# A change to a kernel

A Trainium2 kernel in raw Bass. Each change is traced through the code before it is run; then its result is given, and at the end why.

## The inputs

From the reference program:

~~~python
D_MODEL = 1024
BATCH = 1
SEQ = 256
DEPTH = 2
MEM_LEN = 256
DA_HEADS = 8
DA_HEAD_DIM = 64
DA_V_DIM = 2 * DA_HEAD_DIM
DA_WIDTH = DA_HEADS * DA_V_DIM
QK_WIDTH = DA_HEADS * 2 * DA_HEAD_DIM
LAMBDA_INIT_SCALE = 0.1
CONV_WIDTH = 512
CONV_K = 3
MEM_HEADS = 4
MEM_HEAD_DIM = 128
MEM_WIDTH = MEM_HEADS * MEM_HEAD_DIM
N_BRANCH = 3
ROPE_THETA = 10000.0
Q_BLOCK = 128
N_EXPERTS = 16
N_GROUPS = 4
EXPERTS_PER_GROUP = N_EXPERTS // N_GROUPS
TOP_K = 2
D_FF_EXPERT = 512
EXPERT_BLOCK = 128
LN_EPS = 1e-5
RMS_EPS = 1e-5
DEEPNORM_ALPHA = (2 * DEPTH) ** 0.25
DEEPNORM_BETA = (8 * DEPTH) ** -0.25
IN_SIZES = (QK_WIDTH, QK_WIDTH, DA_WIDTH, CONV_WIDTH, CONV_WIDTH, CONV_WIDTH, MEM_WIDTH, N_BRANCH * D_MODEL)
IN_COLS = sum(IN_SIZES)
IN_SPLITS = tuple(sum(IN_SIZES[:i + 1]) for i in range(len(IN_SIZES) - 1))
CTX_LEN = 256
GRID_W = 64
HEAD_DIM = 64
A_Q_HEADS = 6
A_KV_HEADS = 2
F_GROUPS = 4
F_GROUP_CH = 64
C_Q_HEADS = 6
C_KV_HEADS = 2
WINDOW = 128
NORM_EPS = 1e-6
def setup_inputs(seed=0):
    out = dict(first_inputs(seed))
    for name, value in second_inputs(seed + 1).items():
        if name != "x":
            out[name + "_2"] = value
    return out
def setup_inputs(seed=0):
    import zlib
    import numpy as np
    out = dict(_drawn_inputs(seed))
    spreads = {}
    factors = {'mem': 3.428,
     'lambda_q1': 8.0,
     'lambda_k1': 2.909,
     'lambda_q2': 6.58,
     'lambda_k2': 6.841,
     'diff_subln_g': 8.0,
     'w_mem_kv': 3.347,
     'w_br_mem': 3.481,
     'router_bias': 8.0,
     'b_ada_2': 3.621,
     'g_mix_2': 4.895,
     'q_norm_2': 8.0,
     'k_norm_2': 8.0,
     'sink_2': 8.0}
    for name, (base, spread) in spreads.items():
        noise = np.random.default_rng([zlib.crc32(name.encode()), seed]).standard_normal(out[name].shape)
        drawn = base * np.exp(spread * noise) if base else spread * noise
        out[name] = __import__('jax').numpy.asarray(drawn.astype(out[name].dtype))
    for name, factor in factors.items():
        out[name] = (out[name] * factor).astype(out[name].dtype)
    return out
~~~

## The kernel

This version passes the check below. Parts that the changes do not touch are left out, as marked.

~~~python
from contextlib import ExitStack, contextmanager
import math
import concourse.bass as bass
from concourse import mybir
ALU = mybir.AluOpType
ACT = mybir.ActivationFunctionType
F32 = mybir.dt.float32
I32 = mybir.dt.int32
AX_X = mybir.AxisListType.X
P = 128
D = 1024
DC = D // P
# ... lines 13 to 18 left out
CC = CONV // P
# ... lines 20 to 32 left out
KH = DC // 2
DOWN_PLACES = ((2, 0, 1, 5), (2, 1, 5, 0))
X_BANKS, CTX_TURN_BANKS = ((7, 0), (3, 2)), ((7, 6), (3, 2))
# ... lines 36 to 39 left out
UNIT_SLOTS = [[i if i is None else (TILES1[0] * l + i) % 6 for i in UNIT_AT[l]] for l in range(DEPTH)]
LATE_SLOTS = [(2, 0, 1, 3, 4, 5)[i % 6] for i in range(3 + 2 + FU2 + 6)]
# ... lines 42 to 72 left out
class Counts:
    def __init__(self, engine):
        self.engine, self.k, self.loops = engine, {}, []
# ... lines 76 to 81 left out
    def next(self, name, n=1):
        self.k[name] = self.k.get(name, 0) + n
        return self.value(name)
    @contextmanager
    def loop(self, eng, n, name):
        key = f"{self.engine} {name}"
        steps = LOOP_STEPS.get(key, {})
        before = dict(self.k)
        with eng.Fori(0, n) as i:
            self.loops.append((i, steps))
            yield i
            self.loops.pop()
# ... lines 94 to 99 left out
def build(nc, a, out):
    ctx = ExitStack()
    with ctx:
# ... lines 103 to 114 left out
        s_loaded = [sem(f"slot{i}_loaded") for i in range(RING)]
        s_free = sem("slots_free")
        s_full = {"act": sem("psum_full_for_act"), "dve": sem("psum_full_for_dve")}
# ... lines 118 to 159 left out
        s_first = sem("first_product_copied")
# ... lines 161 to 186 left out
        ring = sb("ring", [P, RING, TILE])
# ... lines 188 to 193 left out
        before = sb("before", [P, P])
# ... lines 195 to 225 left out
        def view(start, *shape):
# ... lines 227 to 232 left out
            elif len(shape) == 3:
# ... lines 234 to 291 left out
        late_rows = view(6144, TC, D)
# ... lines 293 to 314 left out
        down_rows = [ff[:, 4 * i:4 * i + 4, 0:T] for i in range(2 * TC)]
# ... lines 316 to 328 left out
        bank = [banks[:, i, :] for i in range(8)]
# ... lines 330 to 332 left out
        def row_parts(ap):
            return ap.rearrange("p (q t) -> p q t", t=T)
# ... lines 335 to 337 left out
        def _(sp):
# ... lines 339 to 346 left out
            def tile(src, slot=None, start=0):
                s = at[0] % RING if slot is None else slot
# ... lines 349 to 352 left out
            for l in range(DEPTH):
# ... lines 354 to 387 left out
                if l == DEPTH - 1:
                    sp.wait_ge(s_ctx, 1)
                    for tc in range(TC):
                        sp.dma_start(XR[:, tc, :, T:2 * T], row_parts(a["ctx_2"][tc * P:tc * P + P, :])) \
# ... lines 392 to 428 left out
            late = list(LATE_SLOTS)
            for c in range(3):
                tile(a["w_in_2"][3 + c], late.pop(0))
            for c in range(2):
                tile(a["w_out_2"][2 + c], late.pop(0))
            for u in range(FU2):
                tile(a["w_ffn_2"][FU2 + u], late.pop(0))
            for b, (c0, kh) in enumerate(DOWN_BLOCKS):
                for half in range(2):
                    tile(a["w_down_late"][2 * b + half][:, 0:2 * kh * 512], late.pop(0))
# ... lines 439 to 479 left out
        def pairs2(l):
            us = []
            for kind in (0, 1):
                for hp in range(3):
                    for qb in range(TC):
                        us.append((kind, hp, qb, 0, 4))
                    if tokens2(l) > T:
                        for qb in range(TC, 2 * TC):
                            us.append((kind, hp, qb, TC, 2))
# ... lines 489 to 498 left out
        def _(pe):
# ... lines 500 to 504 left out
            def mm(out, weights, moving, start, stop, more=False):
                ins = nc.tensor.matmul(out, weights, moving, start=start, stop=stop)
                if unsent[0] and (more or not stop):
                    ins.then_inc(s_free, unsent[0])
                    unsent[0] = 0
                return ins
# ... lines 511 to 514 left out
            def free(b):
                if b in last:
                    pe.wait_ge(*last.pop(b))
# ... lines 518 to 533 left out
            def next_tile(slot=None):
                s = at[0] % RING if slot is None else slot
                at[0] += 1
                pe.wait_ge(s_loaded[s], C.next(f"loaded{s}", 16))
                return s
            def used(n=1):
                unsent[0] += n
            def slot(s, k, n):
                return ring[:, s, 0:k * n].rearrange("p (k n) -> p k n", k=k)
            def feature_product(w, chunk, src, nt, who, kc=DC, normed=False, turned=False):
                b = ring_bank(who)
                for k in range(kc):
                    if normed:
                        pe.wait_ge(s_norm, C.next("norm"))
                    if turned:
                        row_chunk(k)
# ... lines 550 to 560 left out
            def tile_features(src, nt, who, kc=DC, width=512, fresh=False):
                s = next_tile()
                for c in range(width // P):
                    if fresh and c == 0:
                        fresh_product(slot(s, kc, width))
                    else:
                        feature_product(slot(s, kc, width), c, src, nt, who, kc)
                used()
            def unit(src, sums, summed=0, between=None, last_but_one=None, kh=KH, width=512):
                if kh == KH:
                    wa, wb = (slot(next_tile(), DC, 512) for half in range(2))
                else:
                    w_ = slot(next_tile(), CC, D)
                    wa, wb = w_[:, :, 0:512], w_[:, :, 512:D]
                lo, hi, first, second = slice(0, kh), slice(kh, 2 * kh), slice(0, P), slice(P, T)
                n = C.next("unit_read", 6) - 6
                def product(b, rows, w):
                    free(b)
                    for c in range(0, 512, width):
                        for k in range(kh):
                            ins = mm(bank[b][:, c:c + width], rows[:, k, :], w[:, k, c:c + width],
                                     start=(k == 0), stop=(k == kh - 1), more=(c + width < 512))
                    return ins
# ... lines 584 to 588 left out
                product(0, src[:, lo, first], wa[:, lo, :]).then_inc(s_full["act"], 1)
                last[0] = (s_first, C.next("first"))
                handed(product(1, src[:, hi, first], wa[:, hi, :]), 1, 1)
# ... lines 592 to 595 left out
                handed(product(3, sums[:, 3 * kh:4 * kh, :], wb[:, hi, :]), 3, 4)
                tile_sum_ready()
                handed(product(5, sums[:, 0:kh, :], wa[:, lo, :]), 5, 5)
                tile_sum_ready()
                handed(product(2, sums[:, 2 * kh:3 * kh, :], wb[:, lo, :]), 2, 3)
                tile_sum_ready()
                handed(product(6, sums[:, 1 * kh:2 * kh, :], wb[:, hi, :]), 6, 2)
# ... lines 603 to 605 left out
                handed(product(4, src[:, hi, second], wa[:, hi, :]), 4, 6)
                used(2 if kh == KH else 1)
            def token_blocks(src):
                w = slot(next_tile(), CC, D)
# ... lines 610 to 683 left out
            def row_chunk(k):
# ... lines 685 to 688 left out
            def rows_turned(row, banks_):
                by_vector, by_act = banks_
                pe.wait_ge(s_late_rows_v, C.next("late_rows_v"))
                free(by_vector)
                for j in range(4):
                    ins = nc.tensor.transpose(bank[by_vector][:, j * P:j * P + P],
                                              row[:, 2 + j // 2, (j % 2) * P:(j % 2) * P + P], ident[:])
                ins.then_inc(s_full["dve"], 1)
                last[by_vector] = (s_late_norm_v, C.next("late_norm_v", KH))
                pe.wait_ge(s_late_rows_a, C.next("late_rows_a"))
                free(by_act)
                for j in range(4):
                    ins = nc.tensor.transpose(bank[by_act][:, j * P:j * P + P],
                                              row[:, j // 2, (j % 2) * P:(j % 2) * P + P], ident[:])
                ins.then_inc(s_full["act"], 1)
                last[by_act] = (s_late_norm_a, C.next("late_norm_a", KH))
            def expert_pair(pr, take, done):
# ... lines 706 to 715 left out
                for b, i in ((0, 0), (1, 2)):
                    free(b)
                    w = [slot(take(i + e), DC, FF1) for e in range(2)]
# ... lines 719 to 731 left out
                w = [slot(take(4 + e), FF1 // P, D) for e in range(2)]
# ... lines 733 to 748 left out
                pe.wait_ge(*last.pop(0))
                all_read()
            def expert_pairs():
                xg_copied, yex_copied = [], []
                def gather(pr):
# ... lines 754 to 761 left out
                    xg_copied.append((last[3], last[2]))
# ... lines 763 to 785 left out
                for pr in range(PAIRS):
# ... lines 787 to 790 left out
                    for b in (0, 1):
                        free(b)
                        w = [slot(next_tile(), DC, FF1) for e in range(2)]
# ... lines 794 to 817 left out
                    w = [slot(next_tile(), FF1 // P, D) for e in range(2)]
# ... lines 819 to 827 left out
                    yex_copied.append(last[6])
                def last_scatter():
                    scatter(PAIRS - 1)
                    pe.wait_ge(*last.pop(0))
                return more, last_scatter
            in2 = [slot(c, DC, 512) for c in range(3)]
            def context_chunk(n):
                if n % 4 == 0:
                    next_tile(n // 4)
# ... lines 837 to 862 left out
            for half in range(2):
                pe.wait_ge(*x_copied[half])
                if half:
                    next_tile()
                for c, b in enumerate(FIRST_BANKS):
                    for k in range(4 * half, 4 * half + 4):
                        ins = mm(bank[b][:, 0:T], slot(0, DC, 512)[:, k, c * P:c * P + P], X[:, k, 0:T],
# ... lines 870 to 887 left out
            for l in range(DEPTH):
# ... lines 889 to 915 left out
                def partial_sums(t):
                    w = slot(next_tile(), DC, 512)
# ... lines 918 to 935 left out
                for s in range(len(UNITS1) + 3):
# ... lines 937 to 968 left out
                    if 0 <= s - 3 < len(UNITS1):
                        what, h, n = UNITS1[s - 3]
                        pe.wait_ge(*copied.pop(s - 3))
# ... lines 972 to 991 left out
                unit(oT, o_sums, summed=ROWS_SUMMED[l] + 5 - l, last_but_one=lambda: turned.append(turned_merged(0, 0)))
                w = []
                for tc in range(TC):
                    for t in range(2):
                        if tc == 0:
                            w.append(slot(next_tile(), DC, 512))
                        if tc == 0 and t == 1:
                            turned.append(turned_merged(1, 1))
                            turned.append(turned_merged(1, 0))
                        b = ring_bank("dve")
                        for k in range(DC):
                            if tc + t == 0 and k == 0:
                                pe.wait_ge(*turned[0])
                            if tc + t == 0 and k == 2:
                                turned.append(turned_merged(0, 1))
# ... lines 1007 to 1026 left out
                w_fill = slot(next_tile(), DC, 512)
                def filler(f, k0, k1):
# ... lines 1029 to 1043 left out
                filler(0, 0, 4)
# ... lines 1045 to 1050 left out
                filler(0, 4, DC)
# ... lines 1052 to 1065 left out
                filler(1, 0, DC)
# ... lines 1067 to 1069 left out
                begun = (dict(C.k), dict(last), unsent[0])
# ... lines 1071 to 1074 left out
                with pe.Else():
                    C.k, unsent[0] = dict(begun[0]), begun[2]
                    last.clear()
                    last.update(begun[1])
# ... lines 1079 to 1096 left out
                else:
                    w = slot(next_tile(), DC, 512)
# ... lines 1099 to 1110 left out
            next_tile(0)
            pe.wait_ge(s_tables2, 64)
            def row_unit(weights, tokens, sums, kh, lo_ready=None, hi_ready=None, sums_ready=None, each_used=None,
                         after_second=None, after_fourth=None, after_fifth=None):
# ... lines 1115 to 1117 left out
                lo, hi = slice(0, kh), slice(kh, 2 * kh)
                n = C.next("unit_read", 6) - 6
                def product(b, rows, w, ready=None):
                    free(b)
                    for tc in range(TC):
                        for k in range(kh):
                            if ready and tc == 0:
                                ready(k)
                            ins = mm(bank[b][:, tc * T:tc * T + T], rows[:, k, tc * P:tc * P + P], w[:, k, :],
                                     start=(k == 0), stop=(k == kh - 1))
                    return ins
# ... lines 1129 to 1133 left out
                product(0, x_[:, lo, :], ll, lo_ready).then_inc(s_full["act"], 1)
                last[0] = (s_first, C.next("first"))
                handed(product(1, x_[:, hi, :], hl, hi_ready), 1, 1)
                if after_second:
                    after_second()
                if sums_ready:
                    sums_ready()
                handed(product(2, t4, hh), 2, 4)
# ... lines 1142 to 1144 left out
                handed(product(3, c_[:, lo, :], ll), 3, 3)
# ... lines 1146 to 1148 left out
                handed(product(4, t2, hh), 4, 2)
# ... lines 1150 to 1152 left out
                handed(product(5, t1, lh), 5, 5)
# ... lines 1154 to 1157 left out
                handed(product(6, c_[:, hi, :], hl), 6, 6)
                used()
            def mix_units(out_of, fourier_out):
# ... lines 1161 to 1167 left out
                        pe.wait_ge(*out_of[1])
                for u in range(2):
                    w = slot(next_tile(3 + u), DC, 512)
                    quarters = (w[:, 0:KH, 0:T], w[:, KH:DC, 0:T], w[:, KH:DC, T:2 * T], w[:, 0:KH, T:2 * T])
                    row_unit(quarters, h2, (o_t1, o_t2, o_t4), KH, lo_ready=heads if u == 0 else None,
                             hi_ready=other_heads if u == 0 else None,
                             sums_ready=(lambda: pe.wait_ge(s_tsum, C.next("tsum"))) if u == 0 else None)
                for tc in range(TC):
                    rows_turned(mix_rows[tc], X_BANKS[tc])
            def down_units():
                for u, places in enumerate(DOWN_PLACES):
                    def quarter(s_):
                        start = down_late if s_ == 5 else 0
                        return ring[:, s_, start:start + FK2 * T].rearrange("p (k n) -> p k n", k=FK2)
                    def sums_ready():
                        next_tile(places[2])
                        next_tile(places[3])
                        if u == 0:
                            pe.wait_ge(s_tsum, C.next("tsum", FU2 - FU2 // 2))
                    def turned():
                        for tc in range(TC):
                            rows_turned(down_rows[tc], X_BANKS[tc])
                    if u == 0:
                        pe.wait_ge(s_ff_half, 2 * FU2 - 1)
                    next_tile(places[0])
                    row_unit([quarter(s_) for s_ in places], ff, (ff_t1, ff_t2, ff_t4), FK2,
                             hi_ready=lambda k: k == 0 and next_tile(places[1]), sums_ready=sums_ready, each_used=used,
                             after_second=(lambda: gain_row(down_diag[:, 0:8, :], (6, 7))) if u == 0 else None,
                             after_fourth=(lambda: gain_row(down_diag[:, 8:16, :], (6, 7))) if u == 0 else None,
                             after_fifth=turned if u else None)
# ... lines 1198 to 1204 stand in the diff
                            for k in range(KH):
                                if each and c == 0:
                                    each(k)
                                ins = mm(bank[b][:, c * T:c * T + T], weights[:, k, c * P:c * P + P], tokens[:, k, :],
                                         start=(k == 0), stop=(k == KH - 1))
# ... lines 1210 to 1222 stand in the diff
                        pe.wait_ge(s_tsum, C.next("tsum"))
                    full(gate_up(6, sum3, hc[:, 0:KH, :]), 6, "dve")
                    full(gate_up(4, w[:, 0:KH, 2 * P:4 * P], h_t1), 4, "dve")
                    if u:
                        full(gate_up(1, w[:, KH:DC, 0:2 * P], hx[:, KH:DC, :]), 1, "dve")
                    if u == 0:
                        pe.wait_ge(s_tsum, C.next("tsum"))
                    full(gate_up(3, w[:, KH:DC, 2 * P:4 * P], h_t4), 3, "dve")
                    pe.wait_ge(s_wsum, C.next("wsum"))
                    full(gate_up(2, sum4, hc[:, KH:DC, :]), 2, "dve")
                    used()
            def hidden_turned(u, tc):
                pe.wait_ge(s_late_hid, 2 * u + tc + 1)
                free(7)
                for j in range(LATE_UNITS[u][2]):
                    ins = nc.tensor.transpose(bank[7][:, j * P:j * P + P], late_hid[tc][:, j * P:j * P + P], ident[:])
# ... lines 1239 to 1245 stand in the diff
                    if begins:
                        free(b)
                    for k in range(kh):
                        if ready:
                            ready(k)
                        ins = mm(bank[b][:, 0:width], rows[:, k, :], w[:, k, :], start=(begins and k == 0),
                                 stop=(ends and k == kh - 1))
                    return ins
                def handed(ins, b, nth):
                    if ends:
                        ins.then_inc(s_full["dve"], 1)
# ... lines 1257 to 1264 stand in the diff
                    ins.then_inc(s_late_part, 1)
                if after_first:
                    after_first()
                handed(product(1, src[:, hi, first], wa[:, hi, :], hi_ready), 1, 1)
                if after_second:
                    after_second()
                pe.wait_ge(s_row_sums, summed)
                ins = product(3, sums[:, 3 * kh:4 * kh, :], wb[:, hi, :])
                handed(ins, 3, 3)
                if not ends:
                    ins.then_inc(s_late_part, 1)
                if after_third:
                    after_third()
                tile_sums(1)
                handed(product(5, sums[:, 0:kh, :], wa[:, lo, :]), 5, 5)
                tile_sums(2)
                handed(product(6, sums[:, kh:2 * kh, :], wb[:, hi, :]), 6, 2)
                handed(product(2, sums[:, 2 * kh:3 * kh, :], wb[:, lo, :]), 2, 4)
                tile_sums(1)
                handed(product(4, src[:, hi, second], wa[:, hi, :]), 4, 6)
            def late_tail(out_of, fourier_out):
                rows = h2[:, :, 0:T]
                def heads(k):
                    if k == 0:
                        pe.wait_ge(*out_of[0])
                    if k == 3:
                        pe.wait_ge(*fourier_out[0])
                def other_heads(k):
                    if k == 1:
                        pe.wait_ge(*out_of[1])
                wa, wb = (slot(next_tile(late.pop(0)), DC, 512) for half in range(2))
# ... lines 1296 to 1303 stand in the diff
                    else:
                        wb = ring[:, s, DC * width:2 * DC * width].rearrange("p (k n) -> p k n", k=DC)
# ... lines 1306 to 1315 stand in the diff
                    used(2 if width == 512 else 1)
                u = len(LATE_UNITS) - 1
                for b, (c0, kh) in enumerate(DOWN_BLOCKS):
                    wa, wb = (slot(next_tile(late.pop(0)), 2 * kh, 512) for half in range(2))
                    pe.wait_ge(s_late_ff, (4, 8, 12)[b])
                    late_unit(late_ff[:, c0:c0 + 2 * kh, :], ff_sums[b], wa, wb, kh, 512, ROWS_SUMMED1 + 3 + b, begins=(b == 0),
                              ends=(b == 2), after_first=(lambda: hidden_turned(u, 0)) if b == 0 else None,
                              after_second=(lambda: hidden_turned(u, 1)) if b == 0 else None)
                    used(2)
                release()
            late = list(LATE_SLOTS)
            for l in range(DEPTH):
                nt = tokens2(l)
                evicted = {}
                def turned_values(kind):
                    pe.wait_ge(*evicted[V_AT[kind]])
                    transposes([pj[:, V_AT[kind], k * P:k * P + P] for k in range(4)], ring_bank("act"), "act")
                for t in range(3):
                    w = slot(next_tile(late.pop(0)), DC, 512) if l else in2[t]
                    for c in range(4):
                        n = 4 * t + c
                        if l and n == 3:
                            for tc in range(TC):
                                rows_turned(down_rows[TC + tc], CTX_TURN_BANKS[tc])
                        feature_product(w, c, h2, proj_tokens(l, n) if l else T, "act", normed=(n + l == 0),
                                        turned=(l > 0 and n in (0, 3)))
                        evicted[n] = last[(turn["act"] - 1) % 2]
                        if l == DEPTH - 1 and n in (8, 9):
                            gain_row(gate_diag[n - 8], (0, 1))
                        if n == 4:
# ... lines 1346 to 1387 left out
                for s in range(len(units) + 3):
# ... lines 1389 to 1411 left out
                    elif s == len(units):
# ... lines 1413 to 1427 left out
                    if 0 <= s - 3 < len(units):
                        kind, hp, qb, k0, n = units[s - 3]
                        b = HEADS_OUT[s % 2]
                        pe.wait_ge(*copied.pop(s - 3))
# ... lines 1432 to 1448 left out
        def _(act):
# ... lines 1450 to 1454 left out
            rows.append((stackA, 96, 8, a["g_final_2"].rearrange("(c p) -> c p", p=P)))
            rows.append((stackB, 0, 96, a["b_ada_2"].rearrange("l (c p) -> (l c) p", p=P)))
            rows.append((stackC, 0, 24, a["conv_w"].rearrange("l t (c p) -> (l t c) p", p=P)))
            rows.append((stackC, 24, 2, a["diff_subln_g"]))
            rows.append((stackC, 26, 8, a["c_2"].rearrange("a (c p) -> (a c) p", p=P)))
            rows.append((stackC, 34, 8, a["c_ctx_2"].rearrange("(c p) -> c p", p=P)))
# ... lines 1461 to 1508 left out
            def first_product():
                act.wait_ge(s_full["act"], C.next("full_act"))
                n = C.next("unit", 6)
                if n > 6:
                    act.wait_ge(s_unit_read, n - 10)
                nc.scalar.copy(unit_first, bank[0][:]).then_inc(s_first, 1)
# ... lines 1515 to 1577 left out
            for l in range(DEPTH):
# ... lines 1579 to 1589 left out
                first_product()
# ... lines 1591 to 1594 left out
                first_product()
                branch_gates()
                first_product()
                if l == 0:
                    first_product()
# ... lines 1600 to 1624 left out
                first_product()
# ... lines 1626 to 1628 left out
                first_product()
                branch_gates()
                first_product()
# ... lines 1632 to 1699 left out
            def row_first_copied(w=512):
                act.wait_ge(s_full["act"], C.next("full_act"))
                act.wait_ge(s_unit_read, C.next("unit", 6) - 10)
                nc.scalar.copy(first_p[:, 0:w], bank[0][:, 0:w]).then_inc(s_first, 1)
            def rows_normed(j, rows):
                act.wait_ge(s_late_rows, C.next("late_rows"))
                for tc in range(TC):
                    fn(rows[TC * j + tc], XR[:, tc, :, j * T:j * T + T], ACT.Square, accum_out=moments[:, tc, 0:1])
                act.drain()
                fn(rstd[:].unsqueeze(2), moments[:, :, 0:1], ACT.Sqrt, scale=1.0 / D,
                   bias=tiny[:, 62:63]).then_inc(s_late_root, 1)
                act.wait_ge(s_late_rstd, C.next("late_rstd"))
                for tc in range(TC):
                    fn(rows[TC * j + tc][:, 0:2, :], XR[:, tc, 0:2, j * T:j * T + T], ACT.Copy,
                       scale=rstd[:, tc:tc + 1]).then_inc(s_late_rows_a, 1)
            def row_chunks(j, banks_, l, shift):
                for tc in range(TC):
                    act.wait_ge(s_full["act"], C.next("full_act"))
                    b, t0 = banks_[tc][1], j * T + tc * P
                    for c in range(DC // 2):
                        fn(h2[:, c, t0:t0 + P], bank[b][:, c * P:c * P + P], ACT.Identity, scale=gmod[:, c, j:j + 1],
                           bias=ada[:, l, shift + c, j:j + 1]).then_inc(s_late_norm_a, 1)
            def seven_products():
                def first_copied():
                    act.wait_ge(s_full["act"], C.next("full_act"))
                    nc.scalar.copy(first_p, bank[0][:]).then_inc(s_first, 1)
# ... lines 1726 to 1728 left out
                rows_normed(0, mix_rows)
                row_chunks(0, X_BANKS, 0, 24)
                rows_normed(1, mix_rows)
                first_copied()
                row_chunks(1, CTX_TURN_BANKS, 0, 24)
# ... lines 1734 to 1755 left out
                rows_normed(0, down_rows)
                row_chunks(0, X_BANKS, 1, 0)
                rows_normed(1, down_rows)
            def late_tail():
                def row_root(tc):
                    act.wait_ge(s_late_rows, C.next("late_rows"))
                    fn(row_parts(late_rows[:, tc, :]), XR[:, tc, :, 0:T], ACT.Square, accum_out=moments[:, tc, 0:1])
# ... lines 1763 to 1765 left out
                def row_scaled(tc):
                    act.wait_ge(s_late_rstd, C.next("late_rstd"))
                    fn(row_parts(late_rows[:, tc, 0:512]), XR[:, tc, 0:2, 0:T], ACT.Copy,
# ... lines 1769 to 1774 left out
                def hidden_turned(u):
                    _, c0, n = LATE_UNITS[u]
                    for tc in range(TC):
                        act.wait_ge(s_full["act"], C.next("full_act"))
                        nc.scalar.copy(late_ff[:, c0:c0 + n, tc * P:tc * P + P],
                                       bank[7][:, 0:n * P].rearrange("p (k t) -> p k t", k=n)).then_inc(s_late_ff, 1)
# ... lines 1781 to 1791 left out
                for u, (width, _, _) in enumerate(LATE_UNITS):
                    if u:
                        row_first_copied(width)
                        hidden_turned(u - 1)
# ... lines 1796 to 1798 left out
                hidden_turned(len(LATE_UNITS) - 1)
# ... lines 1800 to 1816 left out
            for l in range(DEPTH):
# ... lines 1818 to 1830 left out
                for n in range(4):
                    if l and n == 3:
                        row_chunks(1, CTX_TURN_BANKS, l, 0)
# ... lines 1834 to 1884 left out
        def _(dve):
# ... lines 1886 to 1911 left out
            def row_sum(src, sums, i, kh=KH):
                lo, hi, first, second = slice(0, kh), slice(kh, 2 * kh), slice(0, P), slice(P, T)
                part_ = lambda i: sums[:, kh * i:kh * i + kh, :]
                a, b, op = ((src[:, lo, second], src[:, hi, second], ALU.add), (part_(0), src[:, lo, first], ALU.subtract),
                            (src[:, lo, first], src[:, lo, second], ALU.subtract),
                            (src[:, hi, first], part_(1), ALU.subtract))[i]
# ... lines 1918 to 1931 left out
            def unit(sa, dst, each=None, more=(), filler=(), kh=KH, second_filled=False):
# ... lines 1933 to 1937 left out
                dve.wait_ge(s_first, C.next("first"))
# ... lines 1939 to 1948 left out
                for do in filler:
# ... lines 1950 to 2087 left out
            for l in range(DEPTH):
                for dst, scale in ((qT, 0.125), (kT, 1.0)):
                    for h in range(HEADS):
                        if l == DEPTH - 1 and dst is qT and h == 4:
# ... lines 2092 to 2094 left out
                        if dst is qT and 1 <= h <= 4:
                            row_sum(X, x_sums1, h - 1)
                        if l == DEPTH - 1 and dst is qT and h == 6:
                            inverse(part[:, 0:T])
                        if l == DEPTH - 1 and dst is kT:
# ... lines 2100 to 2132 left out
                unit(UNIT_SLOTS[l][1], rows(gates), filler=(conv_summed,))
                dve.wait_ge(s_branch_gate, C.next("branch_gate", 2 * TC))
                unit(UNIT_SLOTS[l][2], rows(merged), each=conv_gated, filler=() if l else (lambda: memory_summed(0),), kh=CC // 2)
# ... lines 2136 to 2138 left out
                for s in range(len(UNITS1) + 3):
# ... lines 2140 to 2164 left out
                    if to_fold is not None:
# ... lines 2166 to 2205 left out
                unit(UNIT_SLOTS[l][4], rows(gates), more=(head_variances,),
                     filler=(lambda: head_norm(0), lambda: head_norm(1)))
# ... lines 2208 to 2214 left out
                unit(UNIT_SLOTS[l][5], rows(gates), filler=(heads_normed,))
# ... lines 2216 to 2305 left out
                begun = dict(C.k)
# ... lines 2307 to 2312 left out
                with dve.Else():
                    C.k = dict(begun)
# ... lines 2315 to 2328 left out
            def rms(nt, which, l, scale0, b=0):
                for c in range(DC):
                    if scale0 is not None:
# ... lines 2332 to 2334 left out
                for c in range(DC):
                    if scale0 is not None:
# ... lines 2337 to 2361 left out
            def modulation(l, which, scale0):
                for c in range(DC):
                    tsc(gmod[:, c, :], ada[:, l, scale0 + c, :], 1.0, lncol(which, l, c), ALU.add, ALU.mult)
            def row_gained(j, q, gains, y):
                drain()
                y2 = row_parts(y)
# ... lines 2368 to 2373 left out
            def rows_normed(j, rows):
                dve.wait_ge(s_late_root, C.next("late_root"))
                v.reciprocal(rstd[:], rstd[:])
                drain().then_inc(s_late_rstd, 1)
                for tc in range(TC):
                    tsc(rows[TC * j + tc][:, 2:4, :], XR[:, tc, 2:4, j * T:j * T + T], rstd[:, tc:tc + 1], None,
                        ALU.mult).then_inc(s_late_rows_v, 1)
            def row_chunks(j, banks_, l, shift):
                for tc in range(TC):
                    filled()
                    b, t0 = banks_[tc][0], j * T + tc * P
                    for c in range(DC // 2, DC):
                        tsc(h2[:, c, t0:t0 + P], bank[b][:, (c - 4) * P:(c - 3) * P], gmod[:, c, j:j + 1],
                            ada[:, l, shift + c, j:j + 1], ALU.mult, ALU.add).then_inc(s_late_norm_v, 1)
                C.next("late_norm_a", DC)
            def row_unit(u, weights, gains, loaded=None, gains_ready=(None, None), filler=None, x_done=None,
                         x_normed=None, c_done=None, x_turned=None):
                ll, hl, hh, lh = weights
                y = ctx_gate
                dve.wait_ge(s_first, C.next("first"))
                if loaded:
                    loaded()
                tt(ll, ll, lh, ALU.subtract)
                drain().then_inc(s_tile_sums, 1)
                tt(lh, lh, hh, ALU.add)
                drain().then_inc(s_tile_sums, 1)
                filled()
                tt(y, first_p, bank[1][:], ALU.add).then_inc(s_unit_read, 1)
                if gains_ready[0]:
                    gains_ready[0]()
                row_gained(0, 2 * u, gains[0], y)
                filled()
                tt(hh, hh, ll, ALU.subtract)
                drain().then_inc(s_tile_sums, 1)
                tt(hl, hl, hh, ALU.subtract)
                drain().then_inc(s_tile_sums, 1)
                if filler:
                    filler()
                filled()
                filled()
                tt(u_two, first_p, bank[4][:], ALU.add).then_inc(s_unit_read, 1)
                drain()
                tt(u_three, u_two, bank[3][:], ALU.add).then_inc(s_unit_read, 1)
                drain()
                tt(y, u_three, bank[2][:], ALU.add).then_inc(s_unit_read, 1)
# ... lines 2419 to 2433 stand in the diff
                if c_done:
                    drain().then_inc(s_late_rows, 1)
            def mix_units():
                x_, c_ = h2[:, :, 0:T], h2[:, :, T:2 * T]
                drain()
                tt(o_t1, c_[:, 0:KH, :], x_[:, 0:KH, :], ALU.subtract)
                drain()
                tt(o_t2, c_[:, KH:DC, :], o_t1, ALU.subtract)
                tt(c_[:, 0:KH, :], c_[:, KH:DC, :], c_[:, 0:KH, :], ALU.subtract)
                drain()
                tt(o_t4, x_[:, KH:DC, :], o_t2, ALU.subtract)
                drain().then_inc(s_tsum, 1)
                def early():
                    first_sums()
                    modulation(0, 5, 32)
                for u in range(2):
                    w = ring[:, 3 + u, :].rearrange("p (k n) -> p k n", k=DC)
                    quarters = (w[:, 0:KH, 0:T], w[:, KH:DC, 0:T], w[:, KH:DC, T:2 * T], w[:, 0:KH, T:2 * T])
                    row_unit(u, quarters, gain_rows, filler=None if u else early, x_done=u, c_done=u,
                             x_normed=(lambda: rows_normed(0, mix_rows)) if u else None)
                row_chunks(0, X_BANKS, 0, 24)
                rows_normed(1, mix_rows)
                filled()
                row_chunks(1, CTX_TURN_BANKS, 0, 24)
            def down_units():
                counts = {s_: loads(s_) + 1 + (FU2 + 2 - s_) // 3 if s_ < 3 else loads(s_) for s_ in (0, 1, 2, 5)}
                for u, places in enumerate(DOWN_PLACES):
                    for s_ in places:
                        counts[s_] += 1
                    needed = [(s_, 16 * counts[s_]) for s_ in places[2:]]
                    weights = []
                    for s_ in places:
                        start = down_late if s_ == 5 else 0
                        weights.append(ring[:, s_, start:start + FK2 * T].rearrange("p (k n) -> p k n", k=FK2))
# ... lines 2468 to 2480 stand in the diff
                hx, hc = h2[:, :, 0:T], h2[:, :, T:2 * T]
                fx, fc = ff[:, :, 0:T], ff[:, :, T:2 * T]
                pair = lambda b: bank[b][:].rearrange("p (c t) -> p c t", c=2)
                wide = lambda ap: ap.rearrange("p (c t) -> p c t", c=2)
                dve.wait_ge(s_free, RING + before2)
                for k in range(KH):
                    dve.wait_ge(s_late_norm_a, C.value("late_norm_a") - KH + k + 1)
                    drain()
                    tt(h_t1[:, k, :], hc[:, k, :], hx[:, k, :], ALU.subtract)
                    drain()
                    tt(h_t2[:, k, :], hc[:, k + KH, :], h_t1[:, k, :], ALU.subtract)
                    drain().then_inc(s_tsum, 1)
                tt(hc[:, 0:KH, :], hc[:, KH:DC, :], hc[:, 0:KH, :], ALU.subtract)
                drain().then_inc(s_tsum, 1)
                tt(h_t4, hx[:, KH:DC, :], h_t2, ALU.subtract)
                drain().then_inc(s_tsum, 1)
                for u in range(FU2):
                    c = 2 * u
                    dve.wait_ge(s_first, C.next("first"))
                    filled()
                    done(tt(u_two, first_p, bank[5][:], ALU.add))
                    drain()
                    filled()
                    done(tt(u_three, u_two, bank[6][:], ALU.add))
                    drain()
                    if u < FU2 - 1:
                        w = held(u + 1)
                        sums_but_last(w, unit_sums)
                    filled()
                    tt(fc[:, c:c + 2, :], wide(u_three), pair(4), ALU.add)
# ... lines 2511 to 2544 left out
            def late_tail():
# ... lines 2546 to 2553 left out
                def late_unit(tiles, w, outs, second_filled=False, summed=None):
                    f, two, three, x_ = (ap[:, 0:w] for ap in (first_p, late_two, late_three, late_x))
                    product = lambda b: bank[b][:, 0:w]
                    dve.wait_ge(s_first, C.next("first"))
# ... lines 2558 to 2560 left out
                    outs(0, 0, f, product(1), add)
# ... lines 2562 to 2569 left out
                    tt(two, f, product(6), add).then_inc(s_unit_read, 1)
                    drain()
                    tt(x_, two, product(5), add)
                    drain()
                    outs(0, 1, x_, product(3), add)
                    filled()
                    tt(three, two, product(2), add).then_inc(s_unit_read, 1)
                    drain()
                    outs(1, 1, three, product(5), add)
                    filled()
                    outs(1, 0, three, product(4), sub)
                def gained(gains, tc, half, y):
# ... lines 2582 to 2585 left out
                    tt(x_, x_, row_parts(y), add)
# ... lines 2587 to 2590 left out
                def row_scaled(tc):
                    row_inverse(tc)
                    drain().then_inc(s_late_rstd, 1)
                    tsc(row_parts(late_rows[:, tc, 512:D]), x_part(tc, 1), rstd[:, tc:tc + 1], None, mult) \
# ... lines 2595 to 2608 left out
                tiles_of = lambda n: [ring[:, s_, n * i:n * i + n] for s_ in (slots.pop(0), slots.pop(0)) for i in range(2)]
# ... lines 2610 to 2629 left out
                for u, (w, _, _) in enumerate(LATE_UNITS):
# ... lines 2631 to 2655 left out
                    else:
                        s_ = slots.pop(0)
# ... lines 2658 to 2669 left out
                def ended(tc, half, a_, b_, op):
                    if (tc, half) == (1, 0):
# ... lines 2672 to 2674 left out
                        tt(x_part(1, 0), x_part(1, 0), row_parts(y), sub)
# ... lines 2676 to 2682 left out
                    if (tc, half) == (1, 1):
                        tt(late_three, late_three, part(gain_rows[1], 0), mult)
                        drain()
                        tt(x_part(1, 0), x_part(1, 0), row_parts(late_three), add)
# ... lines 2687 to 2689 left out
                for tc in range(TC):
                    row_inverse(tc)
                    stt(row_parts(out_tok[:, tc, :]), XR[:, tc, :, 0:T], rstd[:, tc:tc + 1], row_parts(final_gain),
# ... lines 2693 to 2698 left out
            for l in range(DEPTH):
                nt = tokens2(l)
                if l == 0:
                    rms(T, 4, 0, 8, 4)
                    drain()
                    for tc in range(TC):
                        tt(XR[:, tc, :, 0:T], row_parts(rows_gained[:, tc, :]), row_parts(ln_bias), ALU.add)
# ... lines 2706 to 2806 left out
def _down_quarters(np, w):
    tiles = []
    for u in range(2):
        for k0, n0 in ((0, 0), (FK2, 0), (FK2, T), (0, T)):
            q = w[k0:k0 + FK2, :, 512 * u + n0:512 * u + n0 + T]
            tiles.append(q.transpose(1, 0, 2).reshape(P, FK2 * T))
    return np.stack(tiles)
def _by_tile(np, name, w):
# ... lines 2815 to 2821 left out
    rows = k // P
    tiles = []
    for m in w:
        for c in range(0, n, width):
            for k0 in range(0, k // P, rows):
                t = m[k0:k0 + rows, :, c:c + width].transpose(1, 0, 2).reshape(P, -1)
                tiles.append(np.pad(t, ((0, 0), (0, rows * width - t.shape[1]))))
# ... lines 2829 to 2837 left out
def _down_blocks(np, down):
    rows = down.reshape(FC2, P, D).transpose(1, 0, 2)
    tiles = []
    for c0, kh in DOWN_BLOCKS:
        for half in range(2):
            t = rows[:, c0:c0 + 2 * kh, 512 * half:512 * half + 512].reshape(P, -1)
            tiles.append(np.pad(t, ((0, 0), (0, TILE - t.shape[1]))))
    return np.stack(tiles)
def kernel(**inputs):
# ... lines 2847 to 2853 left out
    inputs["w_ffn_2"] = _gates_and_ups(np, np.asarray(inputs.pop("w_gate_2")), np.asarray(inputs.pop("w_up_2")))
# ... lines 2855 to 2865 left out
~~~

## The check

Each version is built for the chip and then run in the instruction-level simulator with its race detector on. The run must end, and the outputs must be finite and agree with the reference within bounds. A version can fail by a data race, a semaphore race, a deadlock, NaN or inf, wrong values, a read of memory that it has not written, or a refusal by the build. The simulator fills memory that was never written with NaN and refuses most reads of bytes that still belong to an earlier tile.

## Change 1, to the kernel above

~~~diff
--- before.py
+++ after.py
@@ -1198,7 +1198,8 @@
             def seven_products():
                 hx, hc = h2[:, :, 0:T], h2[:, :, T:2 * T]
                 for u in range(FU2):
-                    w = slot(next_tile(u % 3), DC, 4 * P)
+                    if u != 1:
+                        w = slot(next_tile(u % 3), DC, 4 * P)
                     def gate_up(b, weights, tokens, each=None):
                         free(b)
                         for c in range(2):
@@ -1210,13 +1211,20 @@
                         return ins
                     sum2, sum3, sum4 = unit_sums if u else first_unit_sums
                     summed = (lambda: (s_tsum, C.next("tsum"))) if u == 0 else None
-                    gate_up(0, w[:, 0:KH, 0:2 * P], hx[:, 0:KH, :], row_chunk if u == 0 else None) \
-                        .then_inc(s_full["act"], 1)
-                    last[0] = (s_first, C.next("first"))
+                    def first_product(w_):
+                        gate_up(0, w_[:, 0:KH, 0:2 * P], hx[:, 0:KH, :], row_chunk if u == 0 and w_ is w else None) \
+                            .then_inc(s_full["act"], 1)
+                        last[0] = (s_first, C.next("first"))
+                    if u == 1:
+                        w = w_next
+                    else:
+                        first_product(w)
                     if u == 0:
                         full(gate_up(1, w[:, KH:DC, 0:2 * P], hx[:, KH:DC, :], lambda k: row_chunk(KH + k)), 1, "dve")
                         for tc in range(TC):
                             rows_turned(mix_rows[TC + tc], CTX_TURN_BANKS[tc])
+                        w_next = slot(next_tile(1), DC, 4 * P)
+                        first_product(w_next)
                     pe.wait_ge(s_wsum, C.next("wsum"))
                     full(gate_up(5, sum2, h_t2, (lambda k: pe.wait_ge(*summed())) if u == 0 else None), 5, "dve")
                     if u == 0:
@@ -1239,7 +1247,8 @@
                 ins.then_inc(s_full["act"], 1)
                 last[7] = (s_late_ff, 2 * u + tc + 1)
             def late_unit(src, sums, wa, wb, kh, width, summed, begins=True, ends=True,
-                          lo_ready=None, hi_ready=None, after_first=None, after_second=None, after_third=None):
+                          lo_ready=None, hi_ready=None, after_first=None, after_second=None, after_third=None,
+                          begun=False):
                 lo, hi, first, second = slice(0, kh), slice(kh, 2 * kh), slice(0, P), slice(P, T)
                 n = C.next("unit_read", 6) - 6 if ends else 0
                 def product(b, rows, w, ready=None):
@@ -1257,8 +1266,11 @@
                         last[b] = (s_unit_read, n + nth)
                 def tile_sums(count):
                     pe.wait_ge(s_tile_sums, C.next("tile_sums", count))
-                ins = product(0, src[:, lo, first], wa[:, lo, :], lo_ready)
-                if ends:
+                if not begun:
+                    ins = product(0, src[:, lo, first], wa[:, lo, :], lo_ready)
+                if begun:
+                    pass
+                elif ends:
                     ins.then_inc(s_full["act"], 1)
                     last[0] = (s_first, C.next("first"))
                 else:
@@ -1296,8 +1308,18 @@
                 late_unit(rows, late_sums, wa, wb, KH, 512, ROWS_SUMMED1 + 1, lo_ready=heads, hi_ready=other_heads)
                 used(2)
                 rows_turned(row_parts(late_rows[:, 0, :]), (7, 6))
+                s_next = []
+                def second_unit_begun():
+                    rows_turned(row_parts(late_rows[:, 1, :]), (7, 6))
+                    s_next.append(next_tile(late.pop(0)))
+                    free(0)
+                    for k in range(KH):
+                        ins = mm(bank[0][:], rows[:, k, 0:P], slot(s_next[0], DC, 512)[:, k, :],
+                                 start=(k == 0), stop=(k == KH - 1))
+                    ins.then_inc(s_full["act"], 1)
+                    last[0] = (s_first, C.next("first"))
                 for u, (width, c0, nc_) in enumerate(LATE_UNITS):
-                    s = next_tile(late.pop(0))
+                    s = s_next[0] if u == 1 else next_tile(late.pop(0))
                     wa = ring[:, s, 0:DC * width].rearrange("p (k n) -> p k n", k=DC)
                     if width == 512:
                         wb = slot(next_tile(late.pop(0)), DC, 512)
@@ -1306,10 +1328,10 @@
                     if u == 0:
                         late_unit(rows, late_sums, wa, wb, KH, width, ROWS_SUMMED1 + 2,
                                   lo_ready=row_chunk, hi_ready=lambda k: row_chunk(KH + k),
-                                  after_second=lambda: rows_turned(row_parts(late_rows[:, 1, :]), (7, 6)))
+                                  after_second=second_unit_begun)
                     elif width == 512:
                         late_unit(rows, late_sums, wa, wb, KH, width, ROWS_SUMMED1 + 2, after_first=lambda: hidden_turned(u - 1, 0),
-                                  after_second=lambda: hidden_turned(u - 1, 1))
+                                  after_second=lambda: hidden_turned(u - 1, 1), begun=(u == 1))
                     else:
                         late_unit(rows, late_sums, wa, wb, KH, width, ROWS_SUMMED1 + 2, after_second=lambda: hidden_turned(u - 1, 0),
                                   after_third=lambda: hidden_turned(u - 1, 1))
@@ -2419,15 +2441,19 @@
                 row_gained(0, 2 * u + 1, gains[0], y)
                 if x_done:
                     drain().then_inc(s_late_rows, 1)
+                if x_normed and x_turned:
+                    x_normed()
                 filled()
                 tt(y, u_three, bank[5][:], ALU.add)
                 if gains_ready[1]:
                     gains_ready[1]()
                 row_gained(1, 2 * u + 1, gains[1], y)
+                if x_normed and not x_turned:
+                    x_normed()
                 tt(u_two, u_two, bank[5][:], ALU.add).then_inc(s_unit_read, 1)
                 drain()
-                if x_normed:
-                    x_normed()
+                if x_turned:
+                    x_turned()
                 filled()
                 tt(u_two, u_two, bank[6][:], ALU.add).then_inc(s_unit_read, 1)
                 row_gained(1, 2 * u, gains[1], u_two)
@@ -2468,13 +2494,11 @@
                     def loaded():
                         for s_, n in needed:
                             dve.wait_ge(s_loaded[s_], n)
-                    def x_normed():
-                        rows_normed(0, down_rows)
-                        row_chunks(0, X_BANKS, 1, 0)
                     row_unit(u, weights, gain_rows, loaded=loaded, x_done=u, c_done=u,
                              gains_ready=(None, None) if u else (lambda: dve.wait_ge(s_gain_rows, 1),
                                                                 lambda: dve.wait_ge(s_gain_rows, 2)),
-                             filler=None if u else (lambda: modulation(1, 4, 8)), x_normed=x_normed if u else None)
+                             filler=None if u else (lambda: modulation(1, 4, 8)), x_normed=(lambda: rows_normed(0, down_rows)) if u else None,
+                             x_turned=(lambda: row_chunks(0, X_BANKS, 1, 0)) if u else None)
                 rows_normed(1, down_rows)
                 row_chunks(1, CTX_TURN_BANKS, 1, 0)
             def seven_products():
~~~

### Trace

1. The diff, hunk by hunk.
 - PE `seven_products`: for u=1, `next_tile(1)` and the bank 0 product move into u=0, after the context `rows_turned`.
 - `late_unit`: new `begun`, which skips product 0 and its `s_full["act"]` increment and `last[0]`.
 - PE `late_tail`: `second_unit_begun` runs inside unit 0. It does `rows_turned(..., (7, 6))`, one `late.pop(0)`, and bank 0 matmuls for unit 1.
 - DVE `row_unit`: `x_normed` moves and `x_turned` is split off from it.
 - DVE `down_units`: `rows_normed(0, down_rows)` is passed as `x_normed`, `row_chunks(0, X_BANKS, 1, 0)` as `x_turned`.

2. Closures in `seven_products`. At u=0, `first_product(w)` has `w_ is w`, so `row_chunk` is used. `first_product(w_next)` gets a different object, so no readiness callback is consumed twice. At u=1, `w = w_next` replaces the product. At u=2, `next_tile(2)` and `first_product(w)` run as before. FU2 products reach bank 0 in all, and the "first" counts keep their sequence.

3. Are the operands of the early product ready? It reads `hx[:, 0:KH, :]`. PE has already run `row_chunk(0..3)` for bank 0 and `row_chunk(KH + k)` for bank 1, and u=0's own bank 0 product read the same bytes. The weights are in slot 1, where `next_tile(1)` waits for `s_loaded[1]`. That slot's counter is incremented in the same per-slot order as before, since no other use of slot 1 falls between.

4. Bank 0. Product u=0 sets `last[0] = (s_first, ...)`, and `CTX_TURN_BANKS` are (7,6) and (3,2), so bank 0 is not touched between. The new product's `free(0)` waits for the ACT copy. ACT does `rows_normed(1, mix_rows)`, `first_copied()`, `row_chunks(1, ...)`. PE's transposes need `s_late_rows_a`, given before `first_copied`; PE's `free(0)` needs only `first_copied`. No cycle.

5. Order of `s_full["act"]`. PE gives: u0 first, turned tc0, turned tc1, u1 first. ACT takes: `first_copied`, two in `row_chunks(1)`, then the next. The remaining products of u=0 go to "dve". The orders agree.

6. Can ACT overwrite `first_p` while DVE still reads it for u=0 (`tt(u_two, first_p, bank[5][:], ALU.add)`)? The printed `first_copied` has no read wait, and the ACT loop for later units (1734 to 1755) is left out. Did PE's old order protect it? The old u=1 product came after product 2 of u=0, whose waits are `s_wsum`, `s_tsum` and bank frees. The printed part shows none that follows DVE's reading of bank 5 with `first_p`. A queue of completed matmuls says nothing about DVE, so the protection has to be a wait on ACT's own queue, which the diff leaves unchanged. This rests on left-out lines and remains the main residual risk.

7. Slot release. `used()` at the end of u=0 is sent by the next non-stop matmul. That used to be u=1's bank 0; now it is u=1's bank 5, behind `pe.wait_ge(s_wsum, ...)` and `free(5)`. Does the wsum for u=1 depend on the release? DVE computes it from `held(1)`, slot 1, which is already loaded. The release of slot 0 serves u=3. No cycle. The pending release from the mix units is still sent by u=0's first matmul.

8. Late tail slots. `LATE_SLOTS` runs 2,0,1,3,4,5,2,0,1,... Three go to `w_in_2` and two to `w_out_2`. Unit 0, if wide, takes 5 and 2; unit 1 then takes 0 in the callback and 1 for `wb`. The pop order matches SP's. Is unit 1 wide, as `begun=(u==1)` sits only in that branch? The waits (4, 8, 12) at two increments per unit give six units, and the first down block waits for two of them. `LATE_UNITS` itself is left out, but the new code hard-codes `slot(..., DC, 512)` and `bank[0][:]`, and slot counts suit wide early units. A narrow tail explains the `else` branch.

9. Late first product. It computes `rows[:, k, 0:P]` with the k-th 512-wide chunk, k=0..3, which equals `src[:, lo, first]` times `wa[:, lo, :]`. It runs after `product(1, ..., hi_ready)`, so all eight chunks of the first half were waited for. `free(0)` waits for unit 0's `s_first`. DVE's tile sums change weights only behind `dve.wait_ge(s_first, ...)` for that unit, so unit 1's quarter is intact.

10. ACT order in the late tail. PE gives: unit 0 first, turned row 1, unit 1 first, hidden (0,0), hidden (0,1). ACT for u=1 does `row_first_copied(width)` then `hidden_turned(0)`. It waits for `s_unit_read` at 6m−10, which is two reads into the previous unit: the second is `tt(two, f, product(6), add)`, the last use of `first_p`. So `first_p` is safe even though bank 0 fills early. Unit 0's `used(2)` is now sent by unit 1's product 1, after `hidden_turned(0, 0)`; unit 1's slots 0 and 1 were freed long before, so that wait does not need it.

11. DVE `down_units`, u=1. `rows_normed` now precedes `filled()` for bank 5. Its root wait needs `s_late_rows`, incremented just above by the `x_done` drain. Writing `down_rows` (x half of `ff`) needs products 0 and 1 finished: bank 1's `filled()` was passed. Might product 5's `ff_t1` alias it? ACT's Square writes the whole of `rows[TC * j + tc]` after `s_late_rows` alone, so this order was never held by bank 5.

12. Fill order there. PE gives 5, turned tc0, turned tc1, 6 through `after_fifth`. DVE takes `filled()` for 5, two in `x_turned`, then 6. The transposes' `free(3)` and `free(2)` need reads 3 and 4, and `free(0)` needs `s_first`; all precede.

13. DVE `mix_units`, u=1. There is no `x_turned`, so `rows_normed(0, mix_rows)` runs after `row_gained(1, ...)` and before bank 5's second read. It still follows bank 5's `filled()`, so earlier hazards are unchanged. ACT's root needs `s_late_rows` and two unit reads, both given. `tt(u_two, ...)` still has its `drain()` before the bank 6 add. PE has no `after_fifth`, and its turns follow product 6, as DVE's `row_chunks` does.

14. Weighing: counts, banks, slots and fill orders all agree, and no printed line opens a cycle or race. The riskiest new access is the early u=1 bank 0 product and the `first_p` copy behind it. Bank 0 is closed by `free(0)` on `s_first`; the copy depends on unchanged ACT waits. The forecast is a pass.

Verdict before the run: it passes the check (chance of passing: 82 in 100).

### Result

The version failed with a data race.

~~~text
RaceCondition: Single-core race (core 0)
READ(ring) without proper synchronization with prior op WRITE(ring) that updates slot1_loaded to 592, but this READ only waited on slot1_loaded >= 576. The prior op is SDMA packets on HWDGE queue of SP (qSPDynamicHW) engines 0,1,2,3,4,5,6,7,8,9,10,11,12,13,14,15 (#209 on engine 0).
Prior Instruction I-585 :  SP DMACopy wait:S[slots_free]>=202 out=[dt.float32@ring_set+4096:[[24576, 128], [1, 4096]]] in=[dt.float32@in_w_ffn_2_set+7340032:[[4096, 128], [1, 4096]]] queue=qSPDynamicHW mode=Copy oob_is_err=True cce_op=AluOpType.bypass single_packet=False ant_dge_precooked=True  update:S[slot1_loaded]+=16
Current Instruction I-13481 : DVE TensorTensor wait:S[first_product_copied]>=31 out=[dt.float32@ring_set:[[24576, 128], [1, 2048]]] in=[dt.float32@ring_set+4096:[[24576, 128], [1, 2048]], dt.float32@ring_set:[[24576, 128], [1, 2048]]] op=AluOpType.subtract 
~~~

## Trying a fix

The message has DVE reading `ring_set+4096`, the first 2048 columns of slot 1, behind `first_product_copied` >= 31; the load raises `slot1_loaded` to 592, only 576 is covered. `LATE_SLOTS` gives unit 0 slots 5 and 2, unit 1 slots 0 and 1, so this is unit 1's first subtraction of `wa` and `wb`. DVE learned that both were loaded from `s_first`: PE called `next_tile` for both before product 0. `second_unit_begun` now pops only slot 0, multiplies and lets ACT raise `s_first`; slot 1 is awaited after unit 0. A repair must put both load waits before that product. Taking both tiles in the callback restores this without a hand-counted DVE wait. The early product in `seven_products` belongs to a unit whose weights are all in one tile, so it needs no second wait.

~~~diff
--- before.py
+++ after.py
@@ -1312,5 +1312,5 @@
                 def second_unit_begun():
                     rows_turned(row_parts(late_rows[:, 1, :]), (7, 6))
-                    s_next.append(next_tile(late.pop(0)))
+                    s_next.extend(next_tile(late.pop(0)) for half in range(2))
                     free(0)
                     for k in range(KH):
@@ -1323,5 +1323,5 @@
                     wa = ring[:, s, 0:DC * width].rearrange("p (k n) -> p k n", k=DC)
                     if width == 512:
-                        wb = slot(next_tile(late.pop(0)), DC, 512)
+                        wb = slot(s_next[1] if u == 1 else next_tile(late.pop(0)), DC, 512)
                     else:
                         wb = ring[:, s, DC * width:2 * DC * width].rearrange("p (k n) -> p k n", k=DC)
~~~

Both loads now precede unit 1's bank 0 product, hence the ACT copy and DVE's subtraction. Pop order and per-slot counts stay the same. The new risk is a deadlock on slot 1 inside unit 0, but its earlier `w_in_2` tile was released before, and unit 0's own `used(2)` was unsent at the old wait too. A later fault in the late tail could still be hidden, though earlier phases ran without a report. Chance of passing: 88 in 100.

The patched version passed the check.

The run confirms that waiting for both tiles before the early product closes the race, and that no other fault was behind it in the simulator; the patched version was not run on a chip. The patch cures the fault and keeps the early product, which now cannot begin until `wb` has landed too. The forecast's earlier release of slot 1 rests on left-out lines, as does the width of unit 0 in the cause (`LATE_UNITS`). DVE's subtraction also stands in left-out lines; the message prints it. The "must" above is too strict: the early product reads only `wa`, so a wait on DVE for the load of `wb`, as `loaded()` makes in `down_units`, placed before that subtraction would close the race too. It was not tried.

## Why change 1 failed

The rule is that DVE may read a tile only behind a wait, its own or inherited, that covers the tile's load. In the passing kernel the order was inherited: both load waits on PE, then product 0, PE's increment of `s_full["act"]`, ACT's copy, and `s_first` to DVE. A chip is exposed too: the Trainium skill's page "DMA: Bandwidth & Descriptors" says that only the full completion count shows that data has landed, so stale weights could enter the sum.

The trace in hindsight. Step 9 stopped short. It said "DVE's tile sums change weights only behind `dve.wait_ge(s_first, ...)` for that unit, so unit 1's quarter is intact". That holds for the weights that the early product reads: DVE does not overwrite them too early. The step never asks whether `wb` has been loaded when DVE reads it. Step 8 had the slots right, but checked only pop order, not that the second wait had fallen behind the product that raises `s_first`.

The printed code gave the clue. PE passes `wb` to `late_unit` and waits on `tile_sums`, DVE's `late_unit` opens with `dve.wait_ge(s_first, ...)`, and `down_units` needs an explicit `loaded()` because PE there takes `places[2]` and `places[3]` late.

Step 6 placed the main risk in the copy to `first_p`; the message reports nothing there, and the patched version passes with that part of the change in place. Step 14's "no printed line opens a cycle or race" is false: the diff puts the product that raises `s_first` ahead of the wait for `wb`.

To carry over. When a product that signals another engine is moved earlier, list every load wait that stood before it on the issuing engine, and check that each buffer the signalled engine reads is still covered, including buffers the product itself does not touch.
